# A change to a kernel

A Trainium2 kernel in Tile for eight cores. Each change is traced through the code before it is run; then its result is given, and at the end why.

## The inputs

From the reference program:

~~~python
D_MODEL = 1024
BATCH = 1
SEQ = 1024
DEPTH = 2
N_MIXERS = 2
N_A_LAYERS = (DEPTH + 1) // 2
N_B_LAYERS = DEPTH // 2
A_HEADS = 16
A_HEAD_DIM = 64
A_WIDTH = A_HEADS * A_HEAD_DIM
DILATION_PAIRS = ((128, 1), (512, 4), (2048, 16))
N_DIL = len(DILATION_PAIRS)
A_QBLOCK = 128
A_IN_COLS = N_DIL * 3 * A_WIDTH + A_WIDTH
SSM_INNER = 2 * D_MODEL
SSM_HEAD_DIM = 64
SSM_HEADS = SSM_INNER // SSM_HEAD_DIM
SSM_STATE = 128
SSM_GROUPS = 4
SSM_CONV = 5
SSM_CHUNK = 128
SSM_CONV_DIM = SSM_INNER + 2 * SSM_GROUPS * SSM_STATE
SSM_IN_COLS = SSM_INNER + SSM_CONV_DIM + 2 * SSM_HEADS
DEEPNORM_ALPHA = (2 * DEPTH) ** 0.25
DEEPNORM_BETA = (8 * DEPTH) ** -0.25
LN_EPS = 1e-5
RMS_EPS = 1e-5
kernel_name = "hybrid_dilated_attn_ssd_encoder"
_drawn_inputs = setup_float32
def setup_float32(seed: int = 0) -> dict:
    key = jax.random.key(0)
    ks = jax.random.split(key, 20)
    f32 = jnp.float32
    nrm = lambda k, shape, scale: jax.random.normal(k, shape, f32) * scale
    x = jax.random.normal(ks[0], (BATCH, SEQ, D_MODEL), f32)
    c = jax.random.normal(ks[1], (BATCH, D_MODEL), f32)
    ada_w = nrm(ks[2], (DEPTH, D_MODEL, 3 * D_MODEL), D_MODEL ** -0.5)
    ada_b = nrm(ks[3], (DEPTH, 3 * D_MODEL), 0.02)
    ln_g = 1.0 + nrm(ks[4], (DEPTH, D_MODEL), 0.02)
    ln_b = nrm(ks[5], (DEPTH, D_MODEL), 0.02)
    a_w_in = nrm(ks[6], (N_A_LAYERS, D_MODEL, A_IN_COLS), D_MODEL ** -0.5)
    a_w_out = nrm(ks[7], (N_A_LAYERS, A_WIDTH, D_MODEL), DEEPNORM_BETA * A_WIDTH ** -0.5)
    b_w_in = nrm(ks[8], (N_B_LAYERS, D_MODEL, SSM_IN_COLS), D_MODEL ** -0.5)
    b_conv_w = nrm(ks[9], (N_B_LAYERS, SSM_CONV, SSM_CONV_DIM), SSM_CONV ** -0.5)
    b_conv_b = nrm(ks[10], (N_B_LAYERS, SSM_CONV_DIM), 0.02)
    dt0 = jnp.exp(jax.random.uniform(ks[11], (N_B_LAYERS, 2, SSM_HEADS), f32,
                                     math.log(1e-3), math.log(1e-1)))
    b_dt_bias = dt0 + jnp.log(-jnp.expm1(-dt0))
    b_a_log = jnp.log(jax.random.uniform(ks[12], (N_B_LAYERS, 2, SSM_HEADS), f32, 1.0, 16.0))
    b_d = 1.0 + nrm(ks[13], (N_B_LAYERS, SSM_HEADS), 0.02)
    b_norm_w = 1.0 + nrm(ks[14], (N_B_LAYERS, SSM_INNER), 0.02)
    b_w_out = nrm(ks[15], (N_B_LAYERS, SSM_INNER, D_MODEL), DEEPNORM_BETA * SSM_INNER ** -0.5)
    return {"x": x, "c": c, "ada_w": ada_w, "ada_b": ada_b, "ln_g": ln_g, "ln_b": ln_b,
            "a_w_in": a_w_in, "a_w_out": a_w_out,
            "b_w_in": b_w_in, "b_conv_w": b_conv_w, "b_conv_b": b_conv_b,
            "b_dt_bias": b_dt_bias, "b_a_log": b_a_log, "b_d": b_d,
            "b_norm_w": b_norm_w, "b_w_out": b_w_out}
def setup_float32(seed=0):
    import zlib
    import numpy as np
    out = dict(_drawn_inputs(seed))
    spreads = {}
    factors = {'ada_b': 4.64, 'b_conv_b': 8.0, 'b_d': 8.0, 'b_norm_w': 8.0}
    for name, (base, spread) in spreads.items():
        noise = np.random.default_rng([zlib.crc32(name.encode()), seed]).standard_normal(out[name].shape)
        drawn = base * np.exp(spread * noise) if base else spread * noise
        out[name] = __import__('jax').numpy.asarray(drawn.astype(out[name].dtype))
    for name, factor in factors.items():
        out[name] = (out[name] * factor).astype(out[name].dtype)
    return out
def setup_inputs():
    return {k: jnp.asarray(v).astype(jnp.bfloat16) for k, v in setup_float32(0).items()}
~~~

## The kernel

This version passes the check below. Parts that the changes do not touch are left out, as marked.

~~~python
import numpy as np
import ml_dtypes
import concourse.bass as bass
from concourse import mybir
from concourse.replica_groups import get_cc_xor_peer_info
AF = mybir.ActivationFunctionType
ALU = mybir.AluOpType
AX = mybir.AxisListType
BF = mybir.dt.bfloat16
F32 = mybir.dt.float32
ALL = ("core_a", "core_b", "hbm")
GROUPS = [list(range(8))]
ALPHA = 4.0 ** 0.25
NEG = -1.0e30
def input_shard_spec():
    return {
        "ada_w": (None, None, ALL),
        "ada_b": (None, ALL),
        "b_norm_w": (None, ALL),
        "b_d": (None, ALL),
        "b_dt_bias": (None, None, ALL),
        "b_a_log": (None, None, ALL),
    }
def _const_tables():
# ... lines 25 to 28 left out
    q = np.arange(128)[None, :]
    pp = np.arange(128)[:, None]
    d2 = np.where((q % 2) == (pp % 2), -0.5 * np.abs(q - pp), NEG).astype(np.float32)
    dists = np.concatenate([dist, d2], axis=1).astype(ml_dtypes.bfloat16)
    k, s = np.meshgrid(np.arange(128), np.arange(128), indexing="ij")
# ... lines 34 to 45 left out
    def __init__(self, tc, eng):
        self.tc, self.eng = tc, eng
    def __getattr__(self, name):
        fn = getattr(self.eng, name)
        def call(*a, **k):
            r = fn(*a, **k)
            self.tc.keep_in_program_order(r)
            return r
        return call
def kernel(tc, ins, outs):
    nc = tc.nc
    VP, SP_, PP, GPP = (_InOrder(tc, e) for e in (nc.vector, nc.scalar, nc.tensor, nc.gpsimd))
# ... lines 58 to 63 left out
    V, S, PE, GP = nc.vector, nc.scalar, nc.tensor, nc.gpsimd
    with tc.sbuf_pool(name="persist", bufs=1) as pp, tc.tile_pool(name="dram", bufs=1, space=bass.MemoryType.DRAM) as dram:
        adv = ins["ada_w"].rearrange("l (k p) c -> l p k c", p=128)
        xv = x.rearrange("(t p) d -> p t d", p=128)
        wAv = ins["a_w_in"][0].rearrange("(k p) c -> p k c", p=128)
        bwv = ins["b_w_in"][0].rearrange("(k p) c -> p k c", p=128)
        masks = pp.tile([128, 5, 128], BF, name="masks")
        ident = masks[:, 0, :]
        m_le, m_ge, m_gt, m_lt = (masks[:, i, :] for i in (1, 2, 3, 4))
        prow = pp.tile([16, 128], BF, name="prow")
        prow2 = pp.tile([18, 128], BF, name="prow2")
        woa = pp.tile([128, 8, 1024], BF, name="woa")
        wob = pp.tile([128, 16, 1024], BF, name="wob")
        wz = pp.tile([128, 8, 264], BF, name="wz")
        wx = pp.tile([128, 8, 512], BF, name="wx")
        xown = pp.tile([128, 1024], BF, name="xown")
        g0b = pp.tile([128, 1024], BF, name="g0b")
        b0b = pp.tile([128, 1024], BF, name="b0b")
        par = pp.tile([128, 32], F32, name="par")
        modc = pp.tile([128, 2, 24], F32, name="modc")
        sm8 = pp.tile([128, 24], F32, name="sm8")
        diag = pp.tile([128, 20, 128], BF, name="diag")
        cvp = pp.tile([128, 24], F32, name="cvp")
        DI = pp.tile([128, 4, 128], BF, name="DI")
        G1 = pp.tile([128, 8], F32, name="G1")
        B1 = pp.tile([128, 8], F32, name="B1")
        ones = pp.tile([128, 128], BF, name="ones")
        crow = pp.tile([24, 128], BF, name="crow")
        smb = pp.tile([128, 20], BF, name="smb")
        nrm = pp.tile([128, 1024], BF, name="nrm")
        grow = pp.tile([128, 2, 1024], BF, name="grow")
        h1T = [pp.tile([128, 2, 128], BF, name=f"h1T{i}") for i in range(4)]
        def rsqrt(dst, src, pool, nm):
            mh = pool.tile([128, 1], F32, name=nm)
            V.memset(mh[:], -0.5)
            GP.tensor_tensor(out=dst, in0=src, in1=mh[:], op=ALU.pow)
        with tc.sbuf_pool(name="phA", bufs=1) as pa, tc.psum_pool(name="psg", bufs=4) as psg:
            hT = pa.tile([128, 8, 1024], BF, name="hT")
            qh = [pa.tile([128, 3, 1024], BF, name=f"q{h}") for h in range(2)]
            kh = [pa.tile([128, 3, 1024], BF, name=f"k{h}") for h in range(2)]
            wA = pa.tile([128, 8, 10, 128], BF, name="wA")
            adaw1 = pa.tile([128, 8, 384], BF, name="adaw1")
            biasT = pa.tile([128, 2, 640], BF, name="biasT")
            slp = pa.tile([128, 6], F32, name="slp")
            early_cm = tc.sbuf_pool(name="early", bufs=1)
            pe_ = early_cm.__enter__()
            adaw0 = pe_.tile([128, 8, 384], BF, name="adaw0")
            xs = pe_.tile([128, 8, 1024], BF, name="xs")
            dists = pe_.tile([128, 384], BF, name="dists")
            def ld(out, in_):
                tc.keep_in_program_order(nc.sync.dma_start(out=out, in_=in_))
            ld(adaw0[:], adv[0])
            nc.scalar.dma_start(out=prow[0:8, :], in_=ins["c"][0].rearrange("(a b) -> a b", b=128))
            ld(masks[:, 0, :], masks_d[:, 0:128])
            nc.scalar.dma_start(out=prow[8:14, :], in_=ins["ada_b"].rearrange("l (a b) -> (l a) b", b=128))
            for kk in range(4):
                ld(xs[:, :, kk * 256:(kk + 1) * 256], xv[:, :, kk * 256:(kk + 1) * 256])
            warm = pa.tile([128, 1], F32, name="warm")
            V.memset(warm[:], 0.0)
            S.activation(out=warm[:], in_=warm[:], func=AF.Tanh)
            for h in range(2):
                V.memset(qh[h][64 - 64 * h:128 - 64 * h, 0, :], 0.0)
                V.memset(kh[h][64 - 64 * h:128 - 64 * h, 0, :], 0.0)
            V.memset(ones[:], 1.0)
            epsc = pa.tile([128, 1], F32, name="epsc")
            V.memset(epsc[:], 1e-5)
            aI = pa.tile([128, 2, 128], BF, name="aI")
            a_hi = float(np.asarray(ALPHA).astype(ml_dtypes.bfloat16))
            V.tensor_scalar(out=aI[:, 0, :], in0=ident, scalar1=a_hi, scalar2=None, op0=ALU.mult)
            V.tensor_scalar(out=aI[:, 1, :], in0=ident, scalar1=ALPHA - a_hi, scalar2=None, op0=ALU.mult)
            ps1_cm = tc.psum_pool(name="ps1", bufs=4)
            ps1 = ps1_cm.__enter__()
            pt = ps1.tile([128, 64], BF, name="ip")
            PE.transpose(pt[:, 0:14], prow[0:14, :], masks[0:14, 0, 0:14])
            V.tensor_copy(out=par[:, 0:14], in_=pt[:, 0:14])
            cth = pa.tile([128, 8], F32, name="cth")
            S.activation(out=cth[:], in_=par[:, 0:8], func=AF.Tanh, scale=0.5)
            cnd2 = pa.tile([128, 8], F32, name="cnd2")
            V.scalar_tensor_tensor(out=cnd2[:], in0=cth[:], scalar=1.0, in1=par[:, 0:8], op0=ALU.add, op1=ALU.mult)
            cnd = pa.tile([128, 8], BF, name="cnd")
            V.tensor_scalar(out=cnd[:], in0=cnd2[:], scalar1=0.5, scalar2=None, op0=ALU.mult)
            def mod(l, adw, after=None):
                mps = ps1.tile([128, 4], F32, name="ip")
                for i in range(3):
# ... lines 148 to 150 left out
                mloc = pa.tile([128, 3], F32, name=f"mloc{l}")
                V.tensor_tensor(out=mloc[:], in0=mps[:, 0:3], in1=par[:, 8 + 3 * l:11 + 3 * l], op=ALU.add)
                mall = pa.tile([128, 8, 3], F32, name=f"mall{l}")
                with tc.collective(replica_groups=GROUPS, shared_outs=[mall[:]], sems=1) as cc:
# ... lines 155 to 158 left out
                    cc.wait_inc(cc.sems[0], inc, acquire=[mall[:]])
                (V if l else VP).tensor_copy(out=modc[:, l, :], in_=mall[:].rearrange("p a b -> p (a b)"))
                (V if l else VP).tensor_scalar(out=modc[:, l, 8:16], in0=modc[:, l, 8:16], scalar1=1.0, scalar2=None, op0=ALU.add)
                return mall
            def hold(mloc):
                GP.tensor_copy(out=wA[:, 0, :, 0:1], in_=mloc[:, 0:1].unsqueeze(1).broadcast_to((128, 10, 1)))
                for g in (1, 2):
                    for h in range(2):
                        GP.memset(qh[h][64 - 64 * h:128 - 64 * h, g, :], 0.0)
                        GP.memset(kh[h][64 - 64 * h:128 - 64 * h, g, :], 0.0)
                for h in range(2):
                    GP.memset(kh[h][64 - 64 * h:65 - 64 * h, :, :], 1.0)
            def hold1(mloc):
                GP.tensor_copy(out=woa[:, 0, 0:1], in_=mloc[:, 0:1])
                GP.tensor_copy(out=wob[:, :, 0:1], in_=mloc[:, 0:1].unsqueeze(1).broadcast_to((128, 16, 1)))
            mod(0, adaw0, hold)
            pid = nc.sync.partition_id()
            grp = pid // 2
            def load_w(b):
                ld(wA[:, :, b, :], wAv[:, :, bass.ds(pid * 128 + b * 1024, 128)])
# ... lines 179 to 192 left out
            for j in range(4):
                off = (pid * 256 + j * 128) if j < 2 else (grp * 128 + 2048 + (j - 2) * 512)
                ld(crow[j * 5:(j + 1) * 5, :], ins["b_conv_w"][0][:, bass.ds(off, 128)])
                ld(crow[20 + j:21 + j, :], ins["b_conv_b"][:, bass.ds(off, 128)])
# ... lines 197 to 200 left out
            for k in range(8):
                tps[k] = (psg if k % 2 == 0 else ps1).tile([128, 8, 128], BF, name="g" if k % 2 == 0 else "ip")
                for t in range(8):
                    PE.transpose(tps[k][:, t, :], xs[:, t, k * 128:(k + 1) * 128], ident)
            def hT_half(k, hf):
                cs = slice(hf * 512, (hf + 1) * 512)
                src = tps[k][:].rearrange("p a b -> p (a b)")[:, cs]
                if k in (0, 1, 3, 4, 6):
                    VP.tensor_scalar(out=hT[:, k, cs], in0=src, scalar1=modc[:, 0, 8 + k:9 + k], scalar2=modc[:, 0, k:k + 1], op0=ALU.mult, op1=ALU.add)
                else:
                    SP_.activation(out=hT[:, k, cs], in_=src, func=AF.Identity, scale=modc[:, 0, 8 + k:9 + k], bias=modc[:, 0, k:k + 1])
            hT_half(1, 0)
            hT_half(1, 1)
# ... lines 214 to 221 left out
            pl_cm = tc.sbuf_pool(name="phA2", bufs=1)
            pl = pl_cm.__enter__()
            vw = pl.tile([128, 3, 8, 256], BF, name="vw")
            mrow = pl.tile([65, 3, 1024], BF, name="mrow")
            GP.memset(vw[:, :, :, 64:192], 2.0)
            GP.memset(mrow[:], 0.0)
            def proj_half(b, hf):
                ip = ps1.tile([128, 512], F32, name="ip")
                for n, k in enumerate((1, 2, 0, 5, 3, 7, 4, 6)):
                    PE.matmul(ip[:], lhsT=wA[:, k, b, :], rhs=hT[:, k, hf * 512:(hf + 1) * 512], start=(n == 0), stop=(n == 7))
                return ip
            BANKS1 = [[[0, 7], [1, 2], [3, 4], [5, 6]], [[0, 1], [2, 3], [4, 5], [6, 7]], [[0, 1, 2, 3], [4, 5, 6, 7]]]
            BANKS2 = [[[4, 5], [0, 1], [2, 3], [6, 7]], BANKS1[1], BANKS1[2]]
            def tile_rows(ap, g, t):
                if g == 0:
                    return ap[:, t * 128:(t + 1) * 128]
                if g == 1:
                    r, b = divmod(t, 2)
                    return ap.rearrange("p (i r) -> p r i", r=4)[:, r, b * 128:(b + 1) * 128]
                return ap.rearrange("p (i r) -> p r i", r=8)[:, t, :]
            def win(g, t):
                if g == 0:
                    lo, hi = max(0, 128 * t - 64), min(1024, 128 * t + 192)
                    return lo, hi, lo - (128 * t - 64)
                if g == 1:
                    b = t % 2
                    lo, hi = (0, 192) if b == 0 else (64, 256)
                    return lo, hi, lo - (128 * b - 64)
                return 0, 128, 0
            def win_cols(ap, g, t):
                lo, hi, _ = win(g, t)
                if g == 0:
                    return ap[:, lo:hi]
                if g == 1:
                    return ap.rearrange("p (i r) -> p r i", r=4)[:, t // 2, lo:hi]
                return ap.rearrange("p (i r) -> p r i", r=8)[:, t, :]
            def score(g, tl, h, stat, mov, bias=True, eng=PE):
                bk = psg.tile([128, 512], F32, name="g")
# ... lines 260 to 277 left out
            mt = pl.tile([128, 2, 3, 8], F32, name="mt")
            mtb = pl.tile([128, 48], BF, name="mtb")
            def max_bank(g, tl):
                for h in range(2):
                    bk, rng, o = score(g, tl, h, qh[h][:, g, :], kh[h][:, g, :], False)
                    for (a, b, f), t in zip(rng, tl):
                        junk = pl.tile([128, 256], BF, name="junk", bufs=2)
                        V.tensor_tensor_reduce(out=junk[:, 0:b - a], in0=bk[:, a:b], in1=biasT[:, h, f:f + b - a], scale=1.0, scalar=-3.0e38,
                                               op0=ALU.add, op1=ALU.max, accum_out=mt[:, h, g, t:t + 1])
            def qk_half(g, qi, hf):
                ip = proj_half(3 * g + qi, hf)
                cs = slice(hf * 512, (hf + 1) * 512)
                if qi == 0:
                    S.activation(out=qh[0][0:64, g, cs], in_=ip[0:64, :], func=AF.Copy, scale=0.125)
                    S.activation(out=qh[1][64:128, g, cs], in_=ip[64:128, :], func=AF.Copy, scale=0.125)
                else:
                    S.activation(out=kh[0][0:64, g, cs], in_=ip[0:64, :], func=AF.Copy)
                    V.tensor_copy(out=kh[1][64:128, g, cs], in_=ip[64:128, :])
            def v_quad(g, t0, mid=None):
                ip = ps1.tile([128, 512], F32, name="ip")
# ... lines 298 to 309 left out
            gcol = pl.tile([128, 2, 8], BF, name="gcol")
            g16 = pl.tile([16, 128], BF, name="g16")
            gdr = dram.tile([16, 128], BF, name="gdr")
# ... lines 313 to 316 left out
            for g in range(2):
                for i_ in range(4):
# ... lines 319 to 326 left out
                    if g == 1 and i_ == 2:
                        GP.tensor_copy(out=gcol[:, 0, :], in_=modc[:, 0, 16:24])
                        GP.tensor_copy(out=gcol[:, 1, :], in_=mall1[:].rearrange("p a b -> p (a b)")[:, 16:24])
                        gt = psg.tile([16, 128], BF, name="g")
# ... lines 331 to 334 left out
            tg = pl.tile([128, 1024], BF, name="tg")
            sg = pl.tile([128, 1024], BF, name="sg")
# ... lines 337 to 340 left out
            mTp = psg.tile([48, 128], BF, name="g")
            VP.tensor_copy(out=mtb[:], in_=mt[:].rearrange("p h g t -> p (h g t)"))
            PE.transpose(mTp[:], mtb[:], ident)
            mTn = pl.tile([48, 128], BF, name="mTn")
# ... lines 345 to 348 left out
            for hf in range(2):
                ip = proj_half(9, hf)
                cs = slice(hf * 512, (hf + 1) * 512)
                S.activation(out=tg[:, cs], in_=ip[:], func=AF.Tanh, scale=0.5)
                if hf == 1:
                    tc.keep_in_program_order(S.preload_act_table_set("natural_log_exp_and_others"))
                V.scalar_tensor_tensor(out=sg[:, cs], in0=tg[:, cs], scalar=1.0, in1=ip[:], op0=ALU.add, op1=ALU.mult)
            nmt = pl.tile([65, 1024], BF, name="nmt")
            nm = pl.tile([65, 1024], BF, name="nm")
# ... lines 358 to 372 left out
            pt = psg.tile([128, 64], BF, name="g")
            PE.transpose(pt[:, 0:18], prow2[0:18, :], masks[0:18, 0, 0:18])
            VP.tensor_copy(out=par[:, 14:32], in_=pt[:, 0:18])
            cp = psg.tile([128, 64], BF, name="g")
            PE.transpose(cp[:, 0:24], crow[:, :], masks[0:24, 0, 0:24])
            VP.tensor_copy(out=cvp[:], in_=cp[:, 0:24])
            VP.tensor_copy(out=sm8[:, 0:8], in_=smb[:, 0:8])
            S.activation(out=sm8[:, 8:16], in_=smb[:, 8:16], func=AF.Exp)
            VP.tensor_scalar(out=sm8[:, 8:16], in0=sm8[:, 8:16], scalar1=-1.0, scalar2=None, op0=ALU.mult)
            VP.tensor_copy(out=sm8[:, 16:20], in_=smb[:, 16:20])
            VP.tensor_tensor(out=G1[:], in0=par[:, 14:22], in1=modc[:, 1, 8:16], op=ALU.mult)
            VP.tensor_tensor(out=B1[:], in0=par[:, 22:30], in1=modc[:, 1, 8:16], op=ALU.mult)
            VP.tensor_tensor(out=B1[:], in0=B1[:], in1=modc[:, 1, 0:8], op=ALU.add)
            for k in range(8):
                (VP if k < 5 else GP).tensor_tensor(out=woa[:, k, :], in0=woa[:, k, :], in1=grow[:, 0, :], op=ALU.mult)
            for k in range(6):
                (GP if k < 6 else VP).tensor_tensor(out=wob[:, k, :], in0=wob[:, k, :], in1=grow[:, 1, :], op=ALU.mult)
            items = [(g, tl, h) for g in (2, 1, 0) for tl in BANKS2[g] for h in range(2)]
            AHEAD, ready = 3, {}
            def probs(n):
                g, tl, h = items[n]
                by_dve = (h == 1 or (g > 0 and tl in BANKS2[g][1::2])) and tl != [6, 7]
                bk, rng, o = score(g, tl, h, kh[h][:, g, :], qh[h][:, g, :], not by_dve, PP)
                p_ = pl.tile([128, 512], BF, name="p", bufs=6)
                if by_dve:
                    sc = pl.tile([128, 512], F32, name="sc", bufs=3)
                    if len({(b - a, f) for a, b, f in rng}) == 1:
                        W, f = rng[0][1], rng[0][2]
                        V.tensor_tensor(out=sc[:, 0:o].rearrange("p (a b) -> p a b", b=W), in0=bk[:, 0:o].rearrange("p (a b) -> p a b", b=W),
                                        in1=biasT[:, h, f:f + W].unsqueeze(1).broadcast_to((128, len(tl), W)), op=ALU.add)
                    else:
                        for a, b, f in rng:
                            V.tensor_tensor(out=sc[:, a:b], in0=bk[:, a:b], in1=biasT[:, h, f:f + b - a], op=ALU.add)
                S.activation(out=p_[:, 0:o], in_=(sc if by_dve else bk)[:, 0:o], func=AF.Exp)
                ready[n] = p_, rng
            for g, t0 in ((1, 0), (1, 4), (2, 0), (2, 4)):
                v_quad(g, t0, (lambda: [probs(n) for n in range(2)]) if (g, t0) == (2, 4) else None)
            probs(2)
            ps1_cm.__exit__(None, None, None)
            ps2_cm = tc.psum_pool(name="ps2", bufs=1)
            ps2 = ps2_cm.__enter__()
            ACC = [[ps2.tile([128, 512], F32, name=f"acc{h}{i}") for i in range(2)] for h in range(2)]
            started = set()
            def pv(g, t, h, P):
# ... lines 417 to 423 left out
                elif g == 1:
                    r = t // 2
                    for bnk in range(2):
                        a, b2 = max(lo, bnk * 128), min(hi, bnk * 128 + 128)
                        if a < b2:
                            segs.append((bnk, lambda T, a=a, b2=b2, bnk=bnk: T.rearrange("p (i r) -> p r i", r=4)[:, r, a - bnk * 128:b2 - bnk * 128], P[:, a - lo:b2 - lo]))
                else:
                    for bnk in range(2):
                        segs.append((bnk, lambda T: T.rearrange("p (i r) -> p r i", r=8)[:, t, :], P[:, bnk * 64:(bnk + 1) * 64]))
                for bnk, of, rhs in segs:
                    PP.matmul(of(ACC[h][bnk][:]), lhsT=vw[:, g, t, 128 * h:128 * h + 128], rhs=rhs,
                              start=((bnk, h) not in started), stop=False, skip_group_check=True)
                    started.add((bnk, h))
            for n, (g, tl, h) in enumerate(items):
                if n + AHEAD < len(items):
# ... lines 439 to 442 left out
            yT = pl.tile([128, 1024], BF, name="yT")
            yw = pl.tile([128, 1024], BF, name="ywt")
            rz = pl.tile([128, 1024], BF, name="rz")
            lnz = pl.tile([128, 1024], F32, name="lnz")
            for hf in range(2):
                cs = slice(hf * 512, (hf + 1) * 512)
                S.activation(out=lnz[0:64, cs], in_=ACC[0][hf][64:128, :], func=AF.Ln)
                S.activation(out=lnz[64:128, cs], in_=ACC[1][hf][0:64, :], func=AF.Ln)
                S.activation(out=rz[:, cs], in_=lnz[:, cs], func=AF.Exp, scale=-1.0)
                VP.tensor_tensor(out=yw[0:64, cs], in0=ACC[0][hf][0:64, :], in1=sg[0:64, cs], op=ALU.mult)
                VP.tensor_tensor(out=yw[64:128, cs], in0=ACC[1][hf][64:128, :], in1=sg[64:128, cs], op=ALU.mult)
            for hf in range(2):
                cs = slice(hf * 512, (hf + 1) * 512)
                (VP if hf else GP).tensor_tensor(out=yT[:, cs], in0=yw[:, cs], in1=rz[:, cs], op=ALU.mult)
            for k in range(9, 16):
                VP.tensor_tensor(out=wob[:, k, :], in0=wob[:, k, :], in1=grow[:, 1, :], op=ALU.mult)
            def busy(n, bank):
                for _ in range(n):
                    PP.matmul(bank[:], lhsT=ident, rhs=woa[:, 0, 0:256], start=True, stop=True, skip_group_check=True)
            yR = pl.tile([128, 8, 128], BF, name="yR")
            with tc.collective(replica_groups=GROUPS, shared_outs=[yR[:]], sems=1) as cc:
# ... lines 464 to 466 left out
            ops = [psg.tile([128, 256], F32, name="g") for _ in range(4)]
            ps2_cm.__exit__(None, None, None)
            ps3_cm = tc.psum_pool(name="ps3", bufs=4)
            ps3 = ps3_cm.__enter__()
            for qd in range(4):
                if qd == 3:
                    busy(30, ops[3])
                for i in range(2):
                    PP.matmul(ops[qd][:], lhsT=aI[:, i, :], rhs=xown[:, qd * 256:(qd + 1) * 256], start=(i == 0), stop=False, skip_group_check=True)
            st = pl.tile([128, 4, 6], F32, name="st")
            rb = pl.tile([128, 1024], BF, name="rb")
            negmu = pl.tile([128, 128], BF, name="negmu")
            dgr = pl.tile([128, 128], BF, name="dgr")
            for qd in range(4):
                for R in range(8):
                    PP.matmul(ops[qd][:], lhsT=yR[:, R, :], rhs=woa[:, R, qd * 256:(qd + 1) * 256], start=False, stop=(R == 7), skip_group_check=True)
                VP.bn_stats(out=st[:, qd, :], in_=ops[qd][:])
                if qd < 3:
                    SP_.activation(out=rb[:, qd * 256:(qd + 1) * 256], in_=ops[qd][:], func=AF.Copy)
            spare = ps3.tile([128, 256], F32, name="t")
            busy(11, spare)
            mv = pl.tile([128, 2], F32, name="mv")
            VP.bn_aggr(out=mv[:], in_=st[:])
            VP.tensor_copy(out=rb[:, 768:1024], in_=ops[3][:])
            VP.tensor_scalar(out=negmu[:], in0=ones[:], scalar1=mv[:, 0:1], scalar2=-1.0, op0=ALU.mult, op1=ALU.mult)
            lv = pl.tile([128, 1], F32, name="lv")
            S.activation(out=lv[:], in_=mv[:, 1:2], func=AF.Ln, bias=epsc[:])
            rstd = pl.tile([128, 1], F32, name="rstd")
            S.activation(out=rstd[:], in_=lv[:], func=AF.Exp, scale=-0.5)
            VP.tensor_scalar(out=dgr[:], in0=ident, scalar1=rstd[:], scalar2=None, op0=ALU.mult)
            nmr = pl.tile([128, 1], F32, name="nmr")
            VP.scalar_tensor_tensor(out=nmr[:], in0=mv[:, 0:1], scalar=-1.0, in1=rstd[:], op0=ALU.mult, op1=ALU.mult)
            for q in range(4):
                tp = ps3.tile([128, 2, 128], F32, name="t")
                for i in range(2):
                    k = q * 2 + i
                    PP.matmul(tp[:, i, :], lhsT=rb[:, k * 128:(k + 1) * 128], rhs=dgr[:], start=True, stop=False, skip_group_check=True)
                    PP.matmul(tp[:, i, :], lhsT=negmu[:], rhs=dgr[:], start=False, stop=True, skip_group_check=True)
                for i in range(2):
                    k = q * 2 + i
                    if q % 2 == 0:
                        VP.tensor_scalar(out=h1T[q][:, i, :], in0=tp[:, i, :], scalar1=G1[:, k:k + 1], scalar2=B1[:, k:k + 1], op0=ALU.mult, op1=ALU.add)
                    else:
                        SP_.activation(out=h1T[q][:, i, :], in_=tp[:, i, :], func=AF.Identity, scale=G1[:, k:k + 1], bias=B1[:, k:k + 1])
            for qd in range(4):
                src = ops[qd][:]
                dst = nrm[:, qd * 256:(qd + 1) * 256]
                if qd % 2 == 0:
                    VP.tensor_scalar(out=dst, in0=src, scalar1=rstd[:], scalar2=nmr[:], op0=ALU.mult, op1=ALU.add)
                else:
                    SP_.activation(out=dst, in_=src, func=AF.Identity, scale=rstd[:], bias=nmr[:])
            spare = ps3.tile([128, 256], F32, name="t")
            busy(15, spare)
            ps3_cm.__exit__(None, None, None)
            pl_cm.__exit__(None, None, None)
        with tc.sbuf_pool(name="phB", bufs=1, reuse_waits="tile") as pb, tc.psum_pool(name="pq", bufs=2) as pq:
            Hb = pb.tile([128, 4, 8, 2, 128], BF, name="H")
            H = [Hb[:, i] for i in range(4)]
            with tc.collective(replica_groups=GROUPS, shared_outs=[Hb[:]], sems=4) as cc:
                incs = [cc.remote_dma_broadcast_einops(H[i].rearrange("p r k s -> p r (k s)"), h1T[i][:].rearrange("p k s -> p (k s)"),
                                                       remote_sem=cc.sems[i], repeat="R p f -> S p R f") for i in range(4)]
                for i in range(4):
                    cc.wait_inc(cc.sems[i], incs[i], acquire=[H[i]])
            def busy2(n):
                bank = pq.tile([128, 512], F32, name="ip", bufs=3)
                for _ in range(n):
                    PP.matmul(bank[:], lhsT=ident, rhs=wob[:, 0, 0:512], start=True, stop=True, skip_group_check=True)
            busy2(1)
            ax1 = pb.tile([128, 1024], F32, name="ax1")
            g1b = pb.tile([128, 1024], BF, name="g1b")
            b1b = pb.tile([128, 1024], BF, name="b1b")
# ... lines 538 to 543 left out
            xpad = pb.tile([128, 4, 1028], BF, name="xpad")
            V.memset(xpad[:, :, 0:2], 0.0)
            V.memset(xpad[:, :, 1026:1028], 0.0)
            dtp = pq.tile([128, 8, 8], F32, name="lp", bufs=3)
            first = [pq.tile([128, 512], F32, name="ip", bufs=3) for n in range(3)]
            def xbc(ip, j, hf, ks):
                for k in ks:
                    PE.matmul(ip[:], lhsT=wx[:, k, j * 128:(j + 1) * 128], rhs=H[k // 2][:, hf * 4:hf * 4 + 4, k % 2, :], start=(k == 0), stop=(k == 7))
            for q in range(4):
                ks = (2 * q, 2 * q + 1)
                for c in range(8):
                    for k in ks:
                        PE.matmul(dtp[:, c, :], lhsT=H[q][:, c, k % 2, :], rhs=wz[:, k, 256:264], start=(c == 0 and k == 0), stop=(c == 7 and k == 7), skip_group_check=True)
                for n, j in enumerate((2, 3, 0)):
                    xbc(first[n], j, 0, ks)
            dt = pb.tile([128, 8, 8], F32, name="dt")
            dta = pb.tile([128, 2, 64], F32, name="dta")
            acb = pb.tile([128, 8, 8], BF, name="acb")
            dtv = dt[:].rearrange("p a b -> p (a b)")
            VP.tensor_tensor(out=dt[:], in0=dtp[:], in1=sm8[:, 0:8].unsqueeze(1).broadcast_to((128, 8, 8)), op=ALU.add)
            S.activation(out=dta[:, 0, :], in_=dtv, func=AF.Abs)
            S.activation(out=dta[:, 0, :], in_=dta[:, 0, :], func=AF.Exp, scale=-1.0)
            S.activation(out=dta[:, 1, :], in_=dta[:, 0, :], func=AF.Ln, bias=1.0)
            VP.scalar_tensor_tensor(out=dtv, in0=dtv, scalar=0.0, in1=dta[:, 1, :], op0=ALU.max, op1=ALU.add)
            VP.tensor_tensor(out=acb[:], in0=dt[:], in1=sm8[:, 8:16].unsqueeze(1).broadcast_to((128, 8, 8)), op=ALU.mult)
            acv = acb[:].rearrange("p c (d h) -> p c d h", d=2)
            odm = [m_le, m_ge]
            sdm = [m_gt, m_lt]
            def evac(ip, j, hf):
                dst = xpad[:, j, 2 + hf * 512:2 + (hf + 1) * 512]
                if hf == 0 or j in (0, 3):
                    V.tensor_copy(out=dst, in_=ip[:])
                else:
                    S.activation(out=dst, in_=ip[:], func=AF.Copy)
            for n, j in enumerate((2, 3, 0)):
                if n % 2 == 0:
                    V.tensor_copy(out=xpad[:, j, 2:514], in_=first[n][:])
                else:
                    S.activation(out=xpad[:, j, 2:514], in_=first[n][:], func=AF.Copy)
            dps = pq.tile([128, 3, 64], F32, name="tp", bufs=2)
            for d in range(2):
                rhs = acv[:, :, d, :]
                o0 = dps[:, 0, :].rearrange("p (c d h) -> p c d h", c=8, d=2)[:, :, d, :]
                o1 = dps[:, 1, :].rearrange("p (c d h) -> p c d h", c=8, d=2)[:, :, d, :]
                PE.matmul(o0, lhsT=odm[d], rhs=rhs, start=True, stop=True, skip_group_check=True)
                PE.matmul(o1, lhsT=sdm[d], rhs=rhs, start=True, stop=True, skip_group_check=True)
            PE.matmul(dps[:, 2, :], lhsT=ones[:], rhs=acb[:].rearrange("p a b -> p (a b)"), start=True, stop=True, skip_group_check=True)
            dec = pb.tile([128, 3, 64], F32, name="dec")
            S.activation(out=dec[:], in_=dps[:], func=AF.Exp)
            wst = pb.tile([128, 64], F32, name="wst")
            V.tensor_tensor(out=wst[:], in0=dec[:, 1, :], in1=dtv, op=ALU.mult)
            Lx = pb.tile([128, 8, 2, 512], BF, name="Lx")
            def seg(c, d):
                A = pb.tile([128, 4, 128], BF, name="A", bufs=6)
                (GP if (2 * c + d) % 3 == 2 else V).tensor_tensor(
                    out=A[:], in0=sdm[d].unsqueeze(1).broadcast_to((128, 4, 128)),
                    in1=acv[:, c, d, :].unsqueeze(2).broadcast_to((128, 4, 128)), op=ALU.mult)
                lp = pq.tile([128, 512], F32, name="lp", bufs=3)
                for h in range(4):
                    PE.matmul(lp[:, h * 128:(h + 1) * 128], lhsT=A[:, h, :], rhs=odm[d], start=True, stop=True)
                return S.activation(out=Lx[:, c, d, :], in_=lp[:], func=AF.Exp)
            lst = [(c, d) for c in range(8) for d in range(2)]
            def cols(j, hf):
                ip = pq.tile([128, 512], F32, name="ip", bufs=3)
                xbc(ip, j, hf, range(8))
                evac(ip, j, hf)
            xc = pb.tile([128, 4, 1024], BF, name="xc")
            def conv(j, a, b):
                cp = pq.tile([128, 512], F32, name="ip", bufs=3)
                for t in range(5):
                    PE.matmul(cp[:, 0:b - a], lhsT=diag[:, j * 5 + t, :], rhs=xpad[:, j, a + t:b + t], start=(t == 0), stop=(t == 4))
                with tc.issue_after(last_exp.ins):
                    S.activation(out=xc[:, j, a:b], in_=cp[:, 0:b - a], func=AF.Silu, bias=cvp[:, 20 + j:21 + j])
            for n in range(4):
                if n < 3:
# ... lines 619 to 621 left out
            def conv_v(j, a, b):
                acc = pb.tile([128, 384], F32, name="cacc", bufs=2)
                V.tensor_scalar(out=acc[:, 0:b - a], in0=xpad[:, j, a:b], scalar1=cvp[:, j * 5:j * 5 + 1], scalar2=None, op0=ALU.mult)
                for t in range(1, 5):
                    V.scalar_tensor_tensor(out=acc[:, 0:b - a], in0=xpad[:, j, a + t:b + t], scalar=cvp[:, j * 5 + t:j * 5 + t + 1], in1=acc[:, 0:b - a],
                                           op0=ALU.mult, op1=ALU.add)
                with tc.issue_after(last_exp.ins):
                    S.activation(out=xc[:, j, a:b], in_=acc[:, 0:b - a], func=AF.Silu, bias=cvp[:, 20 + j:21 + j])
            for j in (2, 3):
                conv(j, 0, 384)
# ... lines 632 to 634 left out
            xn = pb.tile([128, 8, 384], BF, name="xn")
            xdt = pb.tile([128, 8, 512], BF, name="xdt")
            St = pb.tile([128, 8, 512], BF, name="St")
            Hs = pb.tile([128, 8, 2, 256], BF, name="Hs")
# ... lines 639 to 641 left out
            def chunk_x(c, eng=None):
                cs = slice(c * 128, (c + 1) * 128)
                tp = pq.tile([128, 3, 128], BF, name="tp", bufs=2)
                for j in range(3):
                    PE.transpose(tp[:, j, :], xc[:, j, cs], ident)
                if c < 3:
                    V.tensor_copy(out=xn[:, c, :], in_=tp[:].rearrange("p a b -> p (a b)"))
                else:
                    S.activation(out=xn[:, c, :], in_=tp[:].rearrange("p a b -> p (a b)"), func=AF.Copy)
                xv4 = xn[:, c, 0:256].rearrange("p (h q) -> p h q", h=4).unsqueeze(1).broadcast_to((128, 2, 4, 64))
                xsts[c] = pb.tile([128, 2, 4, 64], BF, name="xst", bufs=3)
                (eng or V).tensor_tensor(out=xsts[c][:], in0=xv4, in1=ws4[:, c, :, :].unsqueeze(3).broadcast_to((128, 2, 4, 64)), op=ALU.mult)
            def chunk_s(c):
                sp = pq.tile([128, 512], F32, name="lp", bufs=3)
                PE.matmul(sp[:], lhsT=xn[:, c, 256:384], rhs=xsts.pop(c)[:].rearrange("p d h q -> p (d h q)"), start=True, stop=True)
                S.activation(out=St[:, c, :], in_=sp[:], func=AF.Copy)
            def mix(c, eng=GP):
                xv4 = xn[:, c, 0:256].rearrange("p (h q) -> p h q", h=4).unsqueeze(1).broadcast_to((128, 2, 4, 64))
                eng.tensor_tensor(out=xdt[:, c, :].rearrange("p (d h q) -> p d h q", d=2, h=4), in0=xv4,
                                 in1=dt4[:, c, :, :].unsqueeze(3).broadcast_to((128, 2, 4, 64)), op=ALU.mult)
            def cbl(c):
                cs = slice(c * 128, (c + 1) * 128)
                cb = pq.tile([128, 128], F32, name="tp", bufs=2)
                PE.matmul(cb[:], lhsT=xc[:, 2, cs], rhs=xc[:, 3, cs], start=True, stop=True)
                cbm = pb.tile([128, 2, 128], BF, name="cbm", bufs=2)
                V.tensor_tensor(out=cbm[:], in0=cb[:].unsqueeze(1).broadcast_to((128, 2, 128)), in1=masks[:, 1:3, :], op=ALU.mult)
                Lv = Lx[:, c, :, :].rearrange("p d (h l) -> p d h l", h=4)
                V.tensor_tensor(out=Lv, in0=Lv, in1=cbm[:].unsqueeze(2).broadcast_to((128, 2, 4, 128)), op=ALU.mult)
            def entering(c, d):
                p = (c - 1, c + 1)[d]
                if p < 0 or p > 7:
                    return None
                if p in (0, 7) and p == (0, 7)[d]:
                    return St[:, p, d * 256:(d + 1) * 256]
                return Hs[:, c, d, :]
            def step(c, d, eng=False):
                cn = (c + 1, c - 1)[d]
                src = entering(c, d)
                tm = pb.tile([128, 4, 64], BF, name=f"tm{d}", bufs=2)
                (GP if eng else V).tensor_tensor(out=tm[:], in0=src.rearrange("p (h q) -> p h q", h=4),
                                in1=dec[:, 2, c * 8 + d * 4:c * 8 + d * 4 + 4].unsqueeze(2).broadcast_to((128, 4, 64)), op=ALU.mult)
                (GP if eng else V).tensor_tensor(out=Hs[:, cn, d, :], in0=tm[:].rearrange("p h q -> p (h q)"), in1=St[:, c, d * 256:(d + 1) * 256], op=ALU.add)
            for c in range(3):
                chunk_x(c, GP if c == 1 else V)
            for a, b in ((640, 1024), (384, 640)):
                for j in (2, 3):
# ... lines 688 to 704 left out
            sz = pb.tile([128, 8, 256], BF, name="sz")
            def zcol(c):
                zp = pq.tile([128, 256], F32, name="ip", bufs=3)
                for k in range(8):
                    PE.matmul(zp[:], lhsT=H[k // 2][:, c, k % 2, :], rhs=wz[:, k, 0:256], start=(k == 0), stop=(k == 7))
                S.activation(out=sz[:, c, :], in_=zp[:], func=AF.Silu)
            pending = [4, 3, 5, 2, 6, 1, 7, 0]
            def znext():
                if pending:
                    zcol(pending.pop(0))
# ... lines 715 to 731 left out
            pay = pb.tile([128, 8, 258], BF, name="pay")
            ss = pb.tile([128, 8], F32, name="ss")
            later = {4: [(3, 0)], 3: [(4, 1)], 5: [(4, 0)], 2: [(3, 1)], 6: [(5, 0)], 1: [(2, 1)], 7: [(6, 0)], 0: [(1, 1)]}
            tos, ygs = {}, {}
            def stage_a(c):
# ... lines 737 to 740 left out
                yo = pq.tile([128, 512], F32, name="lp", bufs=3)
                for d in dirs:
                    PE.matmul(yo[:, d * 256:(d + 1) * 256], lhsT=xc[:, 3, cs], rhs=entering(c, d), start=True, stop=True, skip_group_check=True)
                to = pb.tile([128, 512], BF, name="to", bufs=3)
                a, b = 4 * dirs[0], 4 * dirs[-1] + 4
# ... lines 746 to 748 left out
            def stage_b(c):
                to = tos.pop(c)
                yp = pq.tile([128, 256], F32, name="ip", bufs=3)
                for h in range(4):
                    hs = slice(h * 64, (h + 1) * 64)
                    PE.matmul(yp[:, hs], lhsT=DI[:, h, :], rhs=xn[:, c, hs], start=(h == 0), stop=False, skip_group_check=True)
                    for d in range(2):
                        PE.matmul(yp[:, hs], lhsT=Lx[:, c, d, h * 128:(h + 1) * 128], rhs=xdt[:, c, d * 256 + h * 64:d * 256 + (h + 1) * 64],
                                  start=False, stop=False, skip_group_check=True)
                for n, o in enumerate(to):
                    PE.matmul(yp[:], lhsT=ident, rhs=o, start=False, stop=(n == len(to) - 1), skip_group_check=True)
                ygs[c] = pb.tile([128, 256], BF, name="yg", bufs=3)
                V.tensor_tensor(out=ygs[c][:], in0=yp[:], in1=sz[:, c, :], op=ALU.mult)
            def stage_c(c):
                yg = ygs.pop(c)
                tp = pq.tile([128, 2, 128], BF, name="tp", bufs=2)
                for j in range(2):
                    PE.transpose(tp[:, j, :], yg[:, j * 128:(j + 1) * 128], ident)
                for j in range(2):
                    if c in (7, 0):
                        V.tensor_scalar(out=pay[:, c, j * 128:(j + 1) * 128], in0=tp[:, j, :], scalar1=par[:, 30 + j:31 + j], scalar2=None, op0=ALU.mult)
                    else:
                        S.activation(out=pay[:, c, j * 128:(j + 1) * 128], in_=tp[:, j, :], func=AF.Identity, scale=par[:, 30 + j:31 + j])
                sq = pb.tile([128, 256], BF, name="sq", bufs=2)
                S.activation(out=sq[:], in_=yg[:], func=AF.Square, accum_out=ss[:, c:c + 1])
# ... lines 774 to 788 left out
            yB = pb.tile([128, 8, 258], BF, name="xpad")
# ... lines 790 to 792 left out
            eps2 = pb.tile([128, 1], F32, name="eps2")
            V.memset(eps2[:], 1e-5)
            sst = pb.tile([128, 1], F32, name="sst")
            rs = pb.tile([128, 1], F32, name="rs")
            VP.reduce_sum(out=sst[:], in_=yB[:, :, 256:258], axis=AX.XY)
            VP.tensor_tensor(out=ax1[:], in0=nrm[:], in1=g0b[:], op=ALU.mult)
            VP.tensor_tensor(out=ax1[:], in0=ax1[:], in1=b0b[:], op=ALU.add)
            VP.tensor_scalar(out=ax1[:], in0=ax1[:], scalar1=ALPHA, scalar2=None, op0=ALU.mult)
            S.activation(out=sst[:], in_=sst[:], func=AF.Ln, scale=1.0 / 2048, bias=eps2[:])
            S.activation(out=rs[:], in_=sst[:], func=AF.Exp, scale=-0.5)
            r2 = pb.tile([128, 1024], F32, name="r2")
            st2 = pb.tile([128, 3, 6], F32, name="st2")
            for n, (a, b) in enumerate(((0, 512), (512, 896), (896, 1024))):
                op = pq.tile([128, 512], F32, name="lp", bufs=3)
                for R in range(8):
                    for j in range(2):
                        PP.matmul(op[:, 0:b - a], lhsT=yB[:, R, j * 128:(j + 1) * 128], rhs=wob[:, 2 * R + j, a:b], start=(R == 0 and j == 0), stop=(R == 7 and j == 1))
                VP.scalar_tensor_tensor(out=r2[:, a:b], in0=op[:, 0:b - a], scalar=rs[:], in1=ax1[:, a:b], op0=ALU.mult, op1=ALU.add)
                VP.bn_stats(out=st2[:, n, :], in_=r2[:, a:b])
            n2 = pb.tile([128, 1024], BF, name="n2")
            mv2 = pb.tile([128, 2], F32, name="mv2")
            VP.bn_aggr(out=mv2[:], in_=st2[:])
            for a in (0, 256):
                VP.scalar_tensor_tensor(out=n2[:, a:a + 256], in0=r2[:, a:a + 256], scalar=mv2[:, 0:1], in1=g1b[:, a:a + 256], op0=ALU.subtract, op1=ALU.mult)
            rstd2 = pb.tile([128, 1], F32, name="rstd2")
            S.activation(out=sst[:], in_=mv2[:, 1:2], func=AF.Ln, bias=eps2[:])
            S.activation(out=rstd2[:], in_=sst[:], func=AF.Exp, scale=-0.5)
            nmr2 = pb.tile([128, 1], F32, name="nmr2")
            o2 = pb.tile([128, 1024], BF, name="o2")
            VP.scalar_tensor_tensor(out=nmr2[:], in0=mv2[:, 0:1], scalar=-1.0, in1=rstd2[:], op0=ALU.mult, op1=ALU.mult)
            for a in (0, 256):
                VP.scalar_tensor_tensor(out=o2[:, a:a + 256], in0=n2[:, a:a + 256], scalar=rstd2[:], in1=b1b[:, a:a + 256], op0=ALU.mult, op1=ALU.add)
            for a in (512, 768):
                SP_.activation(out=n2[:, a:a + 256], in_=r2[:, a:a + 256], func=AF.Identity, scale=rstd2[:], bias=nmr2[:])
            for a in (512, 768):
                VP.tensor_tensor(out=n2[:, a:a + 256], in0=n2[:, a:a + 256], in1=g1b[:, a:a + 256], op=ALU.mult)
                VP.tensor_tensor(out=o2[:, a:a + 256], in0=n2[:, a:a + 256], in1=b1b[:, a:a + 256], op=ALU.add)
            ov = out.rearrange("(r p) d -> p r d", p=128)
            for a in (0, 512):
                nc.sync.dma_start(out=ov[:, 0, a:a + 512], in_=o2[:, a:a + 512])
            PIECES = ((0, 256), (256, 512), (512, 768), (768, 1024))
            fin = Hb[:].rearrange("p a r k s -> p (a r k s)").rearrange("p (r f) -> p r f", r=8)
            with tc.collective(replica_groups=GROUPS, shared_outs=[fin], sems=4) as cc:
                for arm in tc.SwitchCoreId([mybir.EngineType.Pool]):
                    rank = arm.logical % 8
# ... lines 838 to 852 left out
~~~

## The check

Each version is built for the chip and then run in the instruction-level simulator with its race detector on. The run must end, and the outputs must be finite and agree with the reference within bounds. A version can fail by a data race, a semaphore race, a deadlock, NaN or inf, wrong values, a read of memory that it has not written, or a refusal by the build. The simulator fills memory that was never written with NaN and refuses most reads of bytes that still belong to an earlier tile. Tile gives a tile its slot at its first write; tiles of one tag take their slots in the order in which the code first writes them, while other ready work may be reordered; a deadlock over slots is found when the kernel is built.

## Change 1, to the kernel above

~~~diff
--- before.py
+++ after.py
@@ -484,30 +484,24 @@
                 if qd < 3:
                     SP_.activation(out=rb[:, qd * 256:(qd + 1) * 256], in_=ops[qd][:], func=AF.Copy)
             spare = ps3.tile([128, 256], F32, name="t")
-            busy(11, spare)
+            busy(9, spare)
             mv = pl.tile([128, 2], F32, name="mv")
             VP.bn_aggr(out=mv[:], in_=st[:])
+            rstd = pl.tile([128, 1], F32, name="rstd")
+            GP.tensor_scalar(out=rstd[:], in0=mv[:, 1:2], scalar1=1e-5, scalar2=-0.5, op0=ALU.add, op1=ALU.pow)
             VP.tensor_copy(out=rb[:, 768:1024], in_=ops[3][:])
             VP.tensor_scalar(out=negmu[:], in0=ones[:], scalar1=mv[:, 0:1], scalar2=-1.0, op0=ALU.mult, op1=ALU.mult)
-            lv = pl.tile([128, 1], F32, name="lv")
-            S.activation(out=lv[:], in_=mv[:, 1:2], func=AF.Ln, bias=epsc[:])
-            rstd = pl.tile([128, 1], F32, name="rstd")
-            S.activation(out=rstd[:], in_=lv[:], func=AF.Exp, scale=-0.5)
             VP.tensor_scalar(out=dgr[:], in0=ident, scalar1=rstd[:], scalar2=None, op0=ALU.mult)
             nmr = pl.tile([128, 1], F32, name="nmr")
             VP.scalar_tensor_tensor(out=nmr[:], in0=mv[:, 0:1], scalar=-1.0, in1=rstd[:], op0=ALU.mult, op1=ALU.mult)
-            for q in range(4):
-                tp = ps3.tile([128, 2, 128], F32, name="t")
-                for i in range(2):
-                    k = q * 2 + i
-                    PP.matmul(tp[:, i, :], lhsT=rb[:, k * 128:(k + 1) * 128], rhs=dgr[:], start=True, stop=False, skip_group_check=True)
-                    PP.matmul(tp[:, i, :], lhsT=negmu[:], rhs=dgr[:], start=False, stop=True, skip_group_check=True)
-                for i in range(2):
-                    k = q * 2 + i
-                    if q % 2 == 0:
-                        VP.tensor_scalar(out=h1T[q][:, i, :], in0=tp[:, i, :], scalar1=G1[:, k:k + 1], scalar2=B1[:, k:k + 1], op0=ALU.mult, op1=ALU.add)
-                    else:
-                        SP_.activation(out=h1T[q][:, i, :], in_=tp[:, i, :], func=AF.Identity, scale=G1[:, k:k + 1], bias=B1[:, k:k + 1])
+            for k in range(8):
+                tp = ps3.tile([128, 128], F32, name="t")
+                PP.matmul(tp[:], lhsT=rb[:, k * 128:(k + 1) * 128], rhs=dgr[:], start=True, stop=False, skip_group_check=True)
+                PP.matmul(tp[:], lhsT=negmu[:], rhs=dgr[:], start=False, stop=True, skip_group_check=True)
+                if k % 2 == 0:
+                    VP.tensor_scalar(out=h1T[k // 2][:, 0, :], in0=tp[:], scalar1=G1[:, k:k + 1], scalar2=B1[:, k:k + 1], op0=ALU.mult, op1=ALU.add)
+                else:
+                    SP_.activation(out=h1T[k // 2][:, 1, :], in_=tp[:], func=AF.Identity, scale=G1[:, k:k + 1], bias=B1[:, k:k + 1])
             for qd in range(4):
                 src = ops[qd][:]
                 dst = nrm[:, qd * 256:(qd + 1) * 256]
@@ -815,8 +809,7 @@
             for a in (0, 256):
                 VP.scalar_tensor_tensor(out=n2[:, a:a + 256], in0=r2[:, a:a + 256], scalar=mv2[:, 0:1], in1=g1b[:, a:a + 256], op0=ALU.subtract, op1=ALU.mult)
             rstd2 = pb.tile([128, 1], F32, name="rstd2")
-            S.activation(out=sst[:], in_=mv2[:, 1:2], func=AF.Ln, bias=eps2[:])
-            S.activation(out=rstd2[:], in_=sst[:], func=AF.Exp, scale=-0.5)
+            GP.tensor_scalar(out=rstd2[:], in0=mv2[:, 1:2], scalar1=1e-5, scalar2=-0.5, op0=ALU.add, op1=ALU.pow)
             nmr2 = pb.tile([128, 1], F32, name="nmr2")
             o2 = pb.tile([128, 1024], BF, name="o2")
             VP.scalar_tensor_tensor(out=nmr2[:], in0=mv2[:, 0:1], scalar=-1.0, in1=rstd2[:], op0=ALU.mult, op1=ALU.mult)
~~~

### Trace

1. The diff, hunk by hunk.
 - `busy(11, spare)` becomes `busy(9, spare)`: warm-up matmuls into the first `t` bank of `ps3`.
 - `rstd` is allocated earlier and written by one Pool `tensor_scalar` (add 1e-5, pow -0.5) from `mv[:, 1:2]`. `lv` and the Ln/Exp pair are removed, with their read of `epsc`.
 - Four `t` tiles of [128,2,128] become eight of [128,128]. The `h1T` evacuation alternates engine by `k` instead of by `q`.
 - `rstd2` is written by a Pool `tensor_scalar` from `mv2[:, 1:2]`. The second Ln through `sst` and the Exp after it are removed.
 - Parts of the kernel are left out, among them `_const_tables`, `mod`, `score`, `stage_a`, `v_quad` and the bodies of several collectives. Nothing is assumed about them.

2. Does the count 9 matter to any value? `busy` writes `bank[:]` with `start=True, stop=True` each time, from `ident` and `woa[:, 0, 0:256]`. The output is [128,256] F32, 1024 bytes, inside one 2 KiB bank. No line reads `spare` before the next `spare = ps3.tile(...)`. Two fewer matmuls change timing only.

3. Operands of the first Pool instruction. `mv` is `pl.tile([128, 2], F32)` and lives in SBUF. `rstd` is a [128,1] F32 SBUF tile from `pl`. The Trainium skill's PSUM page bars GpSimd from PSUM, and neither operand is there. The start of `mv[:, 1:2]` is 4 bytes past an aligned tile, so it is element aligned. Both scalars are immediates. The ALU op `pow` on Pool is already used by `rsqrt`, as a `tensor_tensor`; that the helper is called is not visible. The Trainium skill does not say whether `tensor_scalar` on this engine takes `pow` as its second op, so a small chance of refusal stays open.

4. Who writes `mv` first? `VP.bn_aggr(out=mv[:], in_=st[:])` precedes the Pool line in the code. `bn_aggr` yields mean in column 0 and variance in column 1, as `scalar1=mv[:, 0:1]` for the mean and the old Ln input `mv[:, 1:2]` agree. The `st` entries 0..3 come from four `bn_stats`. Tile derives the Vector-to-Pool edge from the tile access, and the Pool-to-Vector edge for `dgr` likewise.

5. Arithmetic. Old: exp(-0.5·ln(var+1e-5)). New: (var+1e-5)^(-0.5). With op0=add and op1=pow in that order, the base is var+1e-5 and the exponent -0.5. The variance is non-negative and 1e-5 is added, so the base is above zero and no NaN or infinity arises. The 1e-5 equals `epsc` and the reference LN_EPS.

6. Does the in-order Vector chain close a cycle with Pool? Vector order: `bn_aggr`, `rb[:, 768:1024]` copy, `negmu`, `dgr`, `nmr`. `dgr` waits for Pool; Pool waits for `bn_aggr`, which is earlier on Vector. The Pool instruction is issued through `GP`, not `GPP`, so it is not pinned behind earlier Pool work. Could Pool sit in the `H` broadcast before the pow? That broadcast reads `h1T[i]`, which needs `dgr`, which needs `rstd`; the data edge places the sends after the pow. A wait for peers' readiness is issued inside the helper and is not printed. `Hb` takes space of closed pools, so its readiness may follow the release of `pl` tiles; that would harm only if a Pool wait on peers stood ahead of the pow. The printed lines put the `H` collective well after the pow, and nothing printed shows it being hoisted. Residual doubt only.

7. The `t` slots, `bufs=4`, one bank each.
 - k=3 waits for the release of `spare`, whose only users are nine earlier PE matmuls.
 - k=4 (PE) waits for the Vector read of k=0, which needs only the PE matmuls of k=0.
 - k=7 waits for the Scalar read of k=3. The Scalar order is `rb` copies for qd 0..2, then k=1, 3, 5, 7, then `nrm`; each needs only earlier PE work.
 - The last `spare` waits for the Vector read of k=4.
 Every wait points backward in code order, so the slots cannot deadlock. Banks in total: `psg` 4 and `ps3` 4, eight as before.

8. Is there a bank conflict now that Vector and Scalar alternate? k=0 (Vector) and k=1 (Scalar) lie in banks of different slots, and PE writing k=2 uses a third. With the old layout one bank held two k; now one k per bank, so each bank has one writer and one reader. Slot reuse across engines, such as k=4 over k=0, waits for the release. The `nrm` reads use the `ops` banks: Vector takes qd 0 and 2, Scalar 1 and 3, each its own `psg` slot. Among these reads, Vector and Scalar share no tile, so they do not meet in one bank.

9. Accumulation. For each k: `start=True, stop=False` with `rb`, then `start=False, stop=True` with `negmu`. The first clears the bank's bits and writes columns 0..127; the second adds on those. No other group is open in that bank, so the sum is rb·rstd − mean·rstd, transposed. `dgr` is diagonal with `rstd` and `negmu` holds -mean in every column, as before.

10. Index mapping. k=0 writes `h1T[0][:, 0, :]` with G1 column 0; k=1 `h1T[0][:, 1, :]` with column 1; k=4 `h1T[2][:, 0, :]`; k=7 `h1T[3][:, 1, :]`. The old mapping was k = 2q + i, giving the same halves. All 8 halves are written. The broadcast of `h1T[i]` reads both halves, one from Vector and one from Scalar; both writes are recorded before it, so it depends on both.

11. Removed users. `lv` has no other printed reader. `epsc` keeps its memset; an unread tile harms nothing. `eps2` is still read by `S.activation(out=sst[:], in_=sst[:], func=AF.Ln, ... bias=eps2[:])`. Identity is filler in every table set by the Trainium skill's ScalarE page, and the compiler places a load before each activation that needs one, so the later Exp and Ln find their set.

12. The second pow. `VP.bn_aggr(out=mv2[:])` writes `mv2` first; `rstd2` is SBUF F32 [128,1]. Readers: `nmr2` and `o2` on Vector, `n2` on Scalar, all later in code. The removed Ln wrote `sst`, whose remaining reader is the `rs` Exp, which precedes. Before the final Pool `SwitchCoreId` arm, `o2` needs `rstd2`; if the arm sends output, the data edge holds it behind the pow. Its body is not printed in full.

13. Space: two four-byte tiles are reordered and one removed; there is no growth.

14. Weighing. No certain fault was found. The riskiest new access is the Pool write of `rstd` between Vector's `bn_aggr` and `dgr`; it is closed by the tile dependency through `mv` and `rstd`, and the operands lie in SBUF. What remains is refusal of `pow` in a Pool `tensor_scalar`, or an unseen collective wait on Pool. The forecast is a pass.

Verdict before the run: it passes the check (chance of passing: 88 in 100).

### Result

The version was refused by the build.

~~~text
AssertionError: tensor_scalar on nc.gpsimd: op0=add and op1=pow must each be one of bypass, add, subtract, mult, max, min, is_equal, is_gt, is_ge, is_le, is_lt, the Pool engine's TENSOR_SCALAR op set (neuron-cc: NCC_IXCG966 "Instruction engine check failed (Pool)"; a bit-vector op pair is a Vector-engine-only form there, NCC_IBIR766). not_equal and the bit-vector ops run on nc.vector.tensor_scalar; divide, pow, mod and abs_max on neither engine's tensor_scalar
~~~

## Trying a fix

Steps 3 and 14 left this refusal open: Pool `tensor_scalar` admits `op0=add` but not `op1=pow`. `rstd` meets it first, and `rstd2` repeats the form. Both need the epsilon added apart, then `pow` through Pool `tensor_tensor`, as `rsqrt` writes it; Vector's `tensor_scalar` also lacks `pow`.

~~~diff
--- before.py
+++ after.py
@@ -489,5 +489,6 @@
             VP.bn_aggr(out=mv[:], in_=st[:])
             rstd = pl.tile([128, 1], F32, name="rstd")
-            GP.tensor_scalar(out=rstd[:], in0=mv[:, 1:2], scalar1=1e-5, scalar2=-0.5, op0=ALU.add, op1=ALU.pow)
+            GP.tensor_tensor(out=rstd[:], in0=mv[:, 1:2], in1=epsc[:], op=ALU.add)
+            rsqrt(rstd[:], rstd[:], pl, "lv")
             VP.tensor_copy(out=rb[:, 768:1024], in_=ops[3][:])
             VP.tensor_scalar(out=negmu[:], in0=ones[:], scalar1=mv[:, 0:1], scalar2=-1.0, op0=ALU.mult, op1=ALU.mult)
@@ -810,5 +811,7 @@
                 VP.scalar_tensor_tensor(out=n2[:, a:a + 256], in0=r2[:, a:a + 256], scalar=mv2[:, 0:1], in1=g1b[:, a:a + 256], op0=ALU.subtract, op1=ALU.mult)
             rstd2 = pb.tile([128, 1], F32, name="rstd2")
-            GP.tensor_scalar(out=rstd2[:], in0=mv2[:, 1:2], scalar1=1e-5, scalar2=-0.5, op0=ALU.add, op1=ALU.pow)
+            V.memset(sst[:], -0.5)
+            GP.tensor_tensor(out=rstd2[:], in0=mv2[:, 1:2], in1=eps2[:], op=ALU.add)
+            GP.tensor_tensor(out=rstd2[:], in0=rstd2[:], in1=sst[:], op=ALU.pow)
             nmr2 = pb.tile([128, 1], F32, name="nmr2")
             o2 = pb.tile([128, 1024], BF, name="o2")
~~~

The add reads `epsc` or `eps2`, both 1e-5, and the power reads a column of -0.5, so the formula is unchanged. In `pl` the helper's tile is as large as the removed `lv`; in `pb`, `sst` is free after the `rs` Exp, so no space is added. Tile orders its rewrite and the in-place power. The main risk is a refusal of `pow` in Pool `tensor_tensor`, since no call of `rsqrt` is printed. A fault behind the build refusal is less likely. Chance of passing: 87 in 100.

The patched version passed the check.

The run confirms that the build takes `pow` in a Pool `tensor_tensor` and that the outputs stay within bounds; the patched version was not run on a chip. It cures the fault for the check and keeps the power on Pool at both places. It gives up the single fused instruction: each place now has an add, a power and a Vector `memset`. No run tested either place alone.

## Why change 1 failed

The rule is in the message: both ops of a Pool `tensor_scalar` must belong to that instruction's own set, whatever another instruction of the same engine takes. Before the change Scalar computed both values with an Ln and an Exp, so no `tensor_scalar` held a power. The build stopped at one line and names no tile; likely the one that writes `rstd`, which comes first in the code.

On a chip. The build refuses this version, so no program exists and nothing reaches a chip.

The trace in hindsight. Step 3 went wrong. It found the right instruction, but took `pow` in `rsqrt` as some support for `pow` in `tensor_scalar`, left "a small chance of refusal" open, and step 14 forecast a pass over it. The printed code gave a hint: `rsqrt` does not pass -0.5 as an immediate. It allocates `mh`, runs `V.memset(mh[:], -0.5)` and calls `GP.tensor_tensor(out=dst, in0=src, in1=mh[:], op=ALU.pow)`. Filling a [128,1] tile with a constant suggests that the immediate form was unavailable; the exact op list is in the message.

Step 5's arithmetic was sound but had no bearing on legality. Step 13 says "two four-byte tiles are reordered and one removed"; only `rstd` moves, and `lv` is removed. The slot count of step 7 holds on recount, and the patched version keeps the eight-tile `t` loop. But its words that each Scalar instruction "needs only earlier PE work" are false: the `h1T` evacuations also read `G1` and `B1`, and the `nrm` ones read `rstd` from Pool and `nmr` from Vector. It likewise leaves `G1` and `B1` out for the Vector read of k=0. These are all written earlier in the code, so the finding of no deadlock stands. Step 12 calls the `rs` Exp the remaining reader of `sst`, but the in-place Ln before that Exp reads it too.

To carry over. When a change fuses arithmetic into a Pool `tensor_scalar`, check each of `op0` and `op1` against that instruction's own op set; `pow` being written in a Pool `tensor_tensor` does not make it legal there. A constant filled into a tile where an immediate would do is a reason to suspect that the immediate form is refused.
